# A change to a kernel

A Trainium2 kernel in Tile. Each change is traced through the code before it is run; then its result is given, and at the end why.

## The inputs

From the reference program:

~~~python
D_MODEL = 1024
BATCH = 1
SEQ = 512
DEPTH = 2
CHUNK = 64
N_MIXERS = 2
N_CONV_LAYERS = (DEPTH + 1) // 2
N_SSD_LAYERS = DEPTH // 2
N_MOD = 6
EPS = 1e-6
SC_WIDTH = 3
M_EXPAND = 2
M_D_INNER = M_EXPAND * D_MODEL
M_HEAD_DIM = 64
M_N_HEADS = M_D_INNER // M_HEAD_DIM
M_N_GROUPS = 8
M_HEADS_PER_GROUP = M_N_HEADS // M_N_GROUPS
M_D_STATE = 128
M_CONV_WIDTH = 4
M_CONV_DIM = M_D_INNER + 2 * M_N_GROUPS * M_D_STATE
M_IN_DIM = M_D_INNER + M_CONV_DIM + M_N_HEADS
SSD_CHUNK = CHUNK
D_FF = -(-8 * D_MODEL // (3 * 256)) * 256
kernel_name = "hybrid_shortconv_ssd_streaming_trunk"
_drawn_inputs = setup_inputs
def setup_inputs(seed: int = 0) -> dict:
    key = jax.random.key(seed)
    ks = jax.random.split(key, 20)
    f32 = jnp.float32
    nrm = lambda k, shape, scale: jax.random.normal(k, shape, f32) * scale
    dt_init = jnp.exp(jax.random.uniform(ks[11], (N_SSD_LAYERS, M_N_HEADS), f32,
                                         np.log(1e-3), np.log(1e-1)))
    return {
        "x": nrm(ks[0], (BATCH, SEQ, D_MODEL), 1.0),
        "c": nrm(ks[1], (BATCH, D_MODEL), 1.0),
        "ada_w": nrm(ks[2], (D_MODEL, DEPTH * N_MOD * D_MODEL), 0.5 * D_MODEL ** -0.5),
        "ada_b": nrm(ks[3], (DEPTH * N_MOD * D_MODEL,), 0.02),
        "norm_g": 1.0 + nrm(ks[4], (DEPTH, 4, D_MODEL), 0.02),
        "a_w_in": nrm(ks[5], (N_CONV_LAYERS, D_MODEL, 3 * D_MODEL), D_MODEL ** -0.5),
        "a_conv_w": nrm(ks[6], (N_CONV_LAYERS, SC_WIDTH, D_MODEL), SC_WIDTH ** -0.5),
        "a_w_out": nrm(ks[7], (N_CONV_LAYERS, D_MODEL, D_MODEL), D_MODEL ** -0.5),
        "m_w_in": nrm(ks[8], (N_SSD_LAYERS, D_MODEL, M_IN_DIM), D_MODEL ** -0.5),
        "m_conv_w": nrm(ks[9], (N_SSD_LAYERS, M_CONV_WIDTH, M_CONV_DIM), M_CONV_WIDTH ** -0.5),
        "m_conv_b": nrm(ks[10], (N_SSD_LAYERS, M_CONV_DIM), 0.02),
        "m_dt_bias": dt_init + jnp.log(-jnp.expm1(-dt_init)),
        "m_a_log": jnp.log(jax.random.uniform(ks[12], (N_SSD_LAYERS, M_N_HEADS), f32, 1.0, 16.0)),
        "m_d": 1.0 + nrm(ks[13], (N_SSD_LAYERS, M_N_HEADS), 0.1),
        "m_norm_g": 1.0 + nrm(ks[14], (N_SSD_LAYERS, M_D_INNER), 0.02),
        "m_w_out": nrm(ks[15], (N_SSD_LAYERS, M_D_INNER, D_MODEL), M_D_INNER ** -0.5),
        "f_w_in": nrm(ks[16], (DEPTH, D_MODEL, 2 * D_FF), D_MODEL ** -0.5),
        "f_w_out": nrm(ks[17], (DEPTH, D_FF, D_MODEL), D_FF ** -0.5),
    }
def setup_inputs(seed=0):
    import zlib
    import numpy as np
    out = dict(_drawn_inputs(seed))
    spreads = {}
    factors = {'norm_g': 2.715, 'm_conv_b': 8.0, 'm_d': 28.264, 'm_norm_g': 42.831}
    for name, (base, spread) in spreads.items():
        noise = np.random.default_rng([zlib.crc32(name.encode()), seed]).standard_normal(out[name].shape)
        drawn = base * np.exp(spread * noise) if base else spread * noise
        out[name] = __import__('jax').numpy.asarray(drawn.astype(out[name].dtype))
    for name, factor in factors.items():
        out[name] = (out[name] * factor).astype(out[name].dtype)
    return out
~~~

## The kernel

This version passes the check below. Parts that the changes do not touch are left out, as marked.

~~~python
from contextlib import ExitStack
import concourse.bass as bass
import concourse.tile as tile
from concourse import mybir
from concourse.masks import make_identity, make_upper_triangular
from concourse._compat import with_exitstack
F32 = mybir.dt.float32
F32R = mybir.dt.float32r
AF = mybir.ActivationFunctionType
ALU = mybir.AluOpType
AX = mybir.AxisListType
PSUM = bass.MemoryType.PSUM
DRAM = bass.MemoryType.DRAM
P = 128
T = 512
D = 1024
KD = D // P
DFF = 2816
NF = DFF // P
DIN = 2048
NH = 32
HD = 64
NG = 8
NCH = 4
EPS = 1e-6
PE_ENGINE = mybir.EngineType.PE
HALVES = (slice(0, 256), slice(256, 512))
FULL = slice(0, 512)
MUL, ADD, SUB = ALU.mult, ALU.add, ALU.subtract
# ... lines 30 to 36 left out
):
    nc = tc.nc
    dma = nc.sync.dma_start
    dma_s = nc.scalar.dma_start
    act, dve, pe, pool = nc.scalar, nc.vector, nc.tensor, nc.gpsimd
    consts = ctx.enter_context(tc.tile_pool(name="consts", bufs=1))
    ps = ctx.enter_context(tc.tile_pool(name="ps", bufs=4, space=PSUM))
    dram = ctx.enter_context(tc.tile_pool(name="dram", bufs=1, space=DRAM))
    tmp = ctx.enter_context(tc.tile_pool(name="tmp", bufs=4))
    wst_p = ctx.enter_context(tc.tile_pool(name="wst", bufs=2))
    whl_p = ctx.enter_context(tc.tile_pool(name="whl", bufs=4))
    hp = ctx.enter_context(tc.tile_pool(name="hp", bufs=1))
    def mm_ps(name):
        return ps.tile([P, T], F32, tag="mm", name=name, bufs=4)
    def aux_ps(name, shape=(P, T)):
        return ps.tile(list(shape), F32, tag="aux", name=name, bufs=4)
# ... lines 53 to 60 left out
    eps_t = consts.tile([P, 1], F32, name="eps")
    pool.memset(eps_t, EPS)
    cols1 = consts.tile([P, 112], F32, name="cols1")
    cols2 = consts.tile([P, P], F32, name="cols2")
    cols3 = consts.tile([P, P], F32, name="cols3")
    csil = consts.tile([P, KD], F32, name="csil")
    norm_c = cols1[:, 8:72]
    acw = cols1[:, 72:96]
    mng = cols1[:, 96:112]
    adab = cols2[:, 0:96]
    mcb = cols2[:, 96:128]
# ... lines 72 to 79 stand in the diff
        d_rows = stage[:16, 3, :].rearrange("p (a b) -> p a b", b=HD)
        d16 = stage[:16, 4, 0:2]
        dma_s(stage[0:16, 0, :], m_norm_g.rearrange("i (r p) -> (i r) p", p=P))
        dma_s(stage[:32, 1, :], m_conv_b.rearrange("i (r p) -> (i r) p", p=P))
        dma_s(stage[:, 2, :], m_conv_w.rearrange("i k (r p) -> (i k r) p", p=P))
        dma_s(d16, m_d.rearrange("i (r p) -> (i r) p", p=2))
# ... lines 86 to 95 stand in the diff
    xt = [hp.tile([P, D], F32, name=f"x{t}", tag=f"x{t}") for t in range(4)]
    blocks = consts.tile([P, P], F32, name="blocks")
    pick = consts.tile([P, 4], F32, name="pick")
    def row32():
        return tmp.tile([P, 32], F32, tag="row32", name="row32", bufs=3)
    def ada_units():
        unit = row32()
        dve.tensor_reduce(unit, ident.rearrange("p (g i) -> p i g", g=4), axis=AX.X, op=ADD)
        dve.tensor_copy(blocks.rearrange("p (c i) -> p c i", c=4), unit.unsqueeze(1).to_broadcast([P, 4, 32]))
        dve.tensor_reduce(pick, ident.rearrange("p (g i) -> p g i", g=4), axis=AX.X, op=ADD)
# ... lines 106 to 109 left out
    def ada_finish(sums, dst):
        pt = aux_ps("ada_ps")
        pe.matmul(pt[:, :32], blocks, sums, start=True, stop=True)
        own = row32()
# ... lines 114 to 116 left out
    def ada_madd(acc, w, k):
        if k == 0:
            dve.tensor_scalar(acc, w, csil[:, 0:1], None, MUL)
        else:
            dve.scalar_tensor_tensor(acc, w, csil[:, k:k + 1], acc, MUL, ADD)
    ada_p = []
    def ada_load(col0, kh):
        st = ada_p[0].tile([P, 2, 512], F32, tag="ada", name="ada_st")
        dma(st, ada_w[kh * 256:(kh + 1) * 256, col0:col0 + 512].rearrange("(k p) f -> p k f", p=P))
        return st
    def ada_set(col0):
        acc = ada_p[0].tile([P, 512], F32, tag="acc", name="ada_acc", bufs=2)
        for kh in range(4):
# ... lines 130 to 133 left out
    def ada_fin(col0, sums):
        q = col0 // P
        m = mods[:, q:q + 8]
        ada_finish(sums, m)
        dve.tensor_add(m, m, adab[:, q:q + 8])
        s, kind = divmod(q // 8, 3)
        if kind == 1:
            dve.scalar_tensor_tensor(acol[:, s * 8:s * 8 + 8], m, 1.0, ncol(s, 0, 0, 8), ADD, MUL)
        elif kind == 2:
            dve.tensor_mul(gcol[:, s * 8:s * 8 + 8], m, ncol(s, 1, 0, 8))
# ... lines 144 to 148 left out
        res = []
# ... lines 150 to 160 left out
        acc = ada_p[0].tile([P, 2, P], F32, tag="acc", name="ada0", bufs=2)
        m2 = mods[:, 0:16].rearrange("p (a b) -> p a b", b=8)[:, :, j]
        b2 = adab[:, 0:16].rearrange("p (a b) -> p a b", b=8)[:, :, j]
        pa = aux_ps("ada_pe")
# ... lines 165 to 179 left out
        sums = small(2)
# ... lines 181 to 188 left out
    def load_w(srcs, nk=KD, k0=0, later=None, into=None):
        st = wst_p.tile([P, 8, 256], F32, tag="wst", name="wst")
        o = 0
        for m, c0, n in srcs:
            dma(st[:, :nk, o:o + n], m[k0 * P:(k0 + nk) * P, c0:c0 + n].rearrange("(k p) f -> p k f", p=P))
            o += n
        res = [] if into is None else into
        for b in range(o // P):
            w = whl_p.tile([P, 2, 8, P], F32R, tag="whl", name="whl")
            sw = st[:, :nk, b * P:(b + 1) * P]
            if later is None:
                split_w(sw, w, nk)
            else:
                later.append((lambda sw=sw, w=w: act.copy(w[:, 0, :nk, :], sw),
                              lambda sw=sw, w=w: dve.tensor_tensor(w[:, 1, :nk, :], sw,
                                                                   w[:, 0, :nk, :].bitcast(F32), SUB)))
            res.append(w)
        return res
    def load_wo(m, hf, k0, nk, later=None):
        st = wst_p.tile([P, 4, T], F32, tag="wst", name="wsto")
        dma(st[:, :nk, :], m[k0 * P:(k0 + nk) * P, hf * T:(hf + 1) * T].rearrange("(k p) f -> p k f", p=P))
        res = []
        for k in range(0, nk, 2):
            w = whl_p.tile([P, 2, 2, T], F32R, tag="whl", name="whlo")
# ... lines 213 to 218 left out
    def load_lead(srcs, tile4, aside=False):
        if aside:
            halves = [ada_p[0].tile([P, 4, 256], F32, tag="ada", name="wst") for _ in range(2)]
        else:
            st = wst_p.tile([P, 8, 256], F32, tag="wst", name="wst")
            halves = [st[:, 0:4, :], st[:, 4:8, :]]
        o = 0
        for m, c0, n in srcs:
            src = m[:, c0:c0 + n].rearrange("(k p) f -> p k f", p=P)
            if aside:
                for i in range(2):
                    dma(halves[i][:, :, o:o + n], src[:, 4 * i:4 * i + 4, :])
            else:
                dma(st[:, :, o:o + n], src)
            o += n
            if o % P:
                dve.memset(st[:, :, o:o + P - o % P], 0.0)
                o += P - o % P
        res = []
        for b in range(o // P):
            parts = [tile4([P, 2, 4, P], F32R, "whl4") for _ in range(2)]
            for i, w in enumerate(parts):
                split_w(halves[i][:, :, b * P:(b + 1) * P], w, 4)
# ... lines 242 to 248 stand in the diff
        pe.matmul(dst, w_at(w, 1, kk), a[:, 0, sl], start=False, stop=stop)
    def mm_chunk(pst, w, h, sl=FULL, ks=range(KD)):
        for k in ks:
            mm3(pst[:, sl], w, k, h[k], sl, k == 0, k == KD - 1)
    def k_outer(pss, ws, h, sl, order=tuple(range(KD))):
        for k in order:
            for pst, w in zip(pss, ws):
                mm3(pst[:, sl], w, k, h[k], sl, k == order[0], k == order[-1])
    def in_chunk(w, h):
        pst = mm_ps("ip")
        mm_chunk(pst, w, h)
        return pst
    def h_tiles():
        return [hp.tile([P, 2, T], F32R, tag=f"h{j}", name=f"h{j}") for j in range(KD)]
    def rstd(ss, n=1):
        act.activation(ss, ss, AF.Sqrt, bias=eps_t, scale=1.0 / D)
        dve.reciprocal(ss, ss)
    def small(n):
        return tmp.tile([P, n], F32, tag=f"ss{n}", name="ss", bufs=8)
    gate_d = dram.tile([4, KD, P], F32, name="gate_d")
    def put_gates(s):
        pt = aux_ps("ggp")
        pe.transpose(pt[:KD, :P], gcol[:, s * KD:(s + 1) * KD], ident)
        gr = tmp.tile([P, P], F32, tag="gr", name="gr", bufs=1)[:KD, :]
        dve.tensor_copy(gr, pt[:KD, :P])
        dma(gate_d[s], gr)
    def make_gg(s, gg):
        gg = gg()
        dma(gg, gate_d[s].rearrange("j p -> (j p)").partition_broadcast(P))
        return gg
    def make_h(s, j, hj, src, sl):
# ... lines 280 to 285 left out
        return (value, lambda: act.activation(hj[:, 0, sl], src, AF.Identity, bias=mods[:, q:q + 1],
                                       scale=acol[:, s * 8 + j:s * 8 + j + 1]),
# ... lines 288 to 298 left out
m0_0 m1a_0 sq0_0 b1_0 yg0_0 m1b_0 m0_1 sq1_0 rt1_0 yg1_0 m1a_1 sq0_1 rc1_0 x0_0 m1b_1 b1_1 yg0_1
xs0_0 x1_0 m0_2 sq1_1 b3_0 rt1_1 yg1_1 xs1_0 m1a_2 rc1_1 x0_1 rt3_0 sq0_2 m1b_2 x1_1 xs0_1 rc3_0
yg0_2 m0_3 xs1_1 b3_1 xn1_0 rt3_1 b1_2 xn0_0 rc3_1 m1a_3 xn1_1 xn0_1 sq1_2 tr0_0 m1b_3 u0_0 yg1_2
hi0_0 sq0_3 tr0_1 lo0_0 u0_2 u0_1 yg0_3 hi0_1 hi0_2 lo0_1 sq1_3 lo0_2 k0_0 u0_3 tr0_2 rt1_2 yg1_3
hi0_3 u0_4 lo0_3 hi0_4 b1_3 k0_1 rc1_2 x0_2 rt1_3 tr0_3 u0_5 lo0_4 xs0_2 rc1_3 x0_3 hi0_5 k0_2 x1_2
xs0_3 x1_3 xs1_2 xs1_3 b3_2 b3_3 lo0_5 rt3_2 rt3_3 k0_3 rc3_2 u0_6 xn0_2 rc3_3 u0_7 xn0_3 xn1_2
hi0_6 xn1_3 k0_4 hi0_7 tr1_0 lo0_6 lo0_7 u1_0 u1_1 hi1_0 hi1_1 k0_5 lo1_0 tr1_1 lo1_1 u1_2 u1_3
hi1_2 hi1_3 lo1_2 k0_6 tr1_2 lo1_3 u1_4 hi1_4 u1_5 lo1_4 hi1_5 k0_7 tr1_3 lo1_5 u1_6 u1_7 hi1_6
# ... lines 307 to 313 stand in the diff
            for i, (k, wt, kk) in enumerate(ks):
                a = acts[i] if acts else get_act(k)
                for t in tiles:
                    tk = slice(t * P, (t + 1) * P)
                    pst = ys[hf][t]
                    pe.matmul(pst, a[:, 0, tk], wt[:, 0, kk, :], start=k == 0, stop=False)
                    pe.matmul(pst, a[:, 0, tk], wt[:, 1, kk, :], start=False, stop=False)
                    pe.matmul(pst, a[:, 1, tk], wt[:, 0, kk, :], start=False, stop=k == K - 1)
# ... lines 322 to 330 left out
        def by_row():
            ys[0] = [mk[0](f"y0{t}") for t in range(4)]
            ks, later, acts = [], [], []
# ... lines 334 to 347 left out
        class Boundary:
            def __init__(self, tail):
                self.tail = tail
                self.xn = [xn_tile() for _ in range(4)] if s < 3 else None
                self.st = [{} for _ in range(4)]
                self.yg, self.pt, self.u, self.acc = {}, {}, {}, {}
                self.h = h_tiles() if s < 3 else None
            def junk(self, t, hf):
                return self.xn[t][hf] if s < 3 else t2("junk")
            def cols(self, hf):
                return slice(hf * T, (hf + 1) * T)
            def m0(self, _, t):
                mm_tiles(0, self.tail[0], [t])
            def m1a(self, _, t):
# ... lines 362 to 383 stand in the diff
                c = self.cols(hf)
                dve.scalar_tensor_tensor(xt[t][:, c], self.yg[hf, t], self.st[t]["s1"], xt[t][:, c], MUL, ADD)
                if s == 3:
                    dma(out[0, t * P:(t + 1) * P, c], xt[t][:, c])
            def xs(self, hf, t):
                st = self.st[t]
                if hf == 0:
                    st["s4"] = small(2)
                src, ss = xt[t][:, self.cols(hf)], st["s4"][:, hf:hf + 1]
# ... lines 393 to 419 left out
            def u_(self, hi, j):
                u = self.u[hi, j] = tmp.tile([P, 256], F32, tag="uh", name="u", bufs=2)
                src = self.pt[hi, j // 2][:, j % 2 * 256:(j % 2 + 1) * 256]
# ... lines 423 to 428 left out
            def hi(self, hi, j):
                act.copy(self.h[j][:, 0, HALVES[hi]], self.u[hi, j])
            def lo(self, hi, j):
                sl = HALVES[hi]
                dve.tensor_tensor(self.h[j][:, 1, sl], self.u[hi, j], self.h[j][:, 0, sl].bitcast(F32), SUB)
            def k(self, hi, k):
                for i in range(6):
                    if hi == 0 and i == LATE and k < LATE:
                        continue
                    for kk in (range(LATE + 1) if hi == 0 and (i, k) == (LATE, LATE) else (k,)):
                        if kk == 0 and hi == 0:
                            self.acc[i] = mk[1 if i < 4 else 0]("li")
                        mm3(self.acc[i][:, HALVES[hi]], self.ws[i], kk, self.h[kk], HALVES[hi],
                            kk == 0, kk == KD - 1)
            def rest(self, i):
# ... lines 444 to 454 stand in the diff
                bd.ws = lead()
            with tc.manual_schedule(engines={PE_ENGINE, mybir.EngineType.Activation, mybir.EngineType.DVE}):
                if s == 3:
                    for t in range(4):
                        for step in "m0 sq0 b1 yg0 m1a m1b sq1 yg1 rt1 rc1 x0 x1".split():
                            bd.run(f"{step}_{t}")
                    return None
                for step in BOUNDARY:
                    bd.run(step)
                more = after()
            return bd.h, [bd.acc[i] for i in range(6)], bd.rest, more
        return by_row() if s == 2 else pieces(0), pieces(1), finish
    def out_finish(parts):
        first, second, finish = parts
        for part in (first, second):
            for _ in part:
                pass
        return finish()
    ada_sets = []
    for q0 in (16, 0 + 24, 8 + 24, 16 + 24, 48, 56, 64, 72, 80, 88):
        ada_sets += [q0 * P, q0 * P + 512]
    ada_open = []
    def ada_keep(col0, acc):
        if col0 % D == 0:
            ada_open.append((col0, row32()))
        ada_turn(acc, ada_open[-1][1][:, col0 % D // 32:col0 % D // 32 + 16])
    def ada_next(n):
        for _ in range(max(n, 1)):
            if ada_open and (not ada_sets or ada_sets[0] % D == 0):
                ada_fin(*ada_open.pop())
            if ada_sets and n:
                c0 = ada_sets.pop(0)
                ada_keep(c0, ada_set(c0))
    w_in0, w_out0 = a_w_in[0], a_w_out[0]
# ... lines 489 to 496 stand in the diff
            return gx.tile([P, D], F32, tag="gg", name="gg", bufs=1)
        def tile4(shape, dtype, name):
            return actp.tile(shape, dtype, tag="a", name=name)
        def xn_tile():
            xn = tile4([P, 2, T], F32, "xn")
            return xn[:, 0, :], xn[:, 1, :]
        h = [hp.tile([P, 2, T], F32R, tag=f"h{j}", name=f"h{j}") for j in range(4)]
        rows = actp.tile([P, 8, P], F32, tag="a", name="rows")
# ... lines 505 to 507 left out
        xn = [hp.tile([P, D], F32, tag=f"h{4 + t}", name=f"xn{t}") for t in range(4)]
        lead_src = {}
        xf2s = ([ada_p[0].tile([P, 2, T], F32, tag="ada", name="xf") for _ in range(3)]
                + [gx.tile([P, 2, T], F32, tag="gg", name="xf", bufs=1)])
        def lead_load(kp, step=2):
            st = lead_src[kp] = wst_p.tile([P, 2, 768], F32, tag="wst", name="wst_l")
# ... lines 514 to 520 left out
        lead = {}
        def lead_tiles(kp):
            lead[kp] = (whl_p.tile([P, 2, 2, T], F32R, tag="whl", name="whl_l"),
                        actp.tile([P, 2, 2, 256], F32R, tag="a", name="whl_b"))
# ... lines 525 to 542 left out
        def rows_root(t, acc, bias=eps_t):
# ... lines 544 to 562 left out
        with tc.manual_schedule(engines={PE_ENGINE, mybir.EngineType.SP, mybir.EngineType.Activation,
                                         mybir.EngineType.DVE}):
# ... lines 565 to 668 left out
                        ada_acc.append(ada_p[0].tile([P, 512], F32, tag="acc", name="ada_acc", bufs=2))
# ... lines 670 to 720 left out
        acts = []
        for jp in range(0, KD, 2):
# ... lines 723 to 742 left out
            if jp == 4:
                put_gates(0)
                gg = make_gg(0, gg_tile)
                vectors = other_vectors(actp.tile([P, 8, P], F32, tag="a", name="rows2"))
                next(vectors)
        next(vectors)
        def ffn_lead(i, tile4):
            w1 = f_w_in[i]
            return lambda: [w for c0 in (0, DFF, 256)
# ... lines 752 to 800 stand in the diff
        ysp = ph.enter_context(tc.tile_pool(name="ysp", bufs=5, reuse_waits="tile"))
        sp = core.enter_context(tc.tile_pool(name="sp", bufs=1, reuse_waits="tile"))
        cs_d = dram.tile([NH, T], F32, name="cs_d")
        ecs_d = dram.tile([NH, T], F32, name="ecs_d")
        rg_d = [dram.tile([NCH, P], F32, name=f"rg_d{g}") for g in range(NG)]
        dt_tok = consts.tile([P, NH, NCH], F32, name="dt_tok")
        cs_tok = consts.tile([P, NH, NCH], F32, name="cs_tok")
        dte_tok = consts.tile([P, NH, NCH], F32, name="dte_tok")
# ... lines 809 to 811 left out
        def st1(name, bufs=1, shape=(P, T)):
            return sp.tile(list(shape), F32, name=name, tag=name, bufs=bufs)
        def dt_raw(psd):
            raw = t2("raw")[:NH, :]
# ... lines 816 to 885 left out
            def __init__(self, g):
                self.g = g
                self.xs = [st1(f"xs{q}", 2) for q in range(2)]
                self.bt, self.ct = st1("bt", 2), st1("ct", 2)
                self.wx = self.wbc = None
# ... lines 891 to 1027 left out
        split = {}
# ... lines 1029 to 1031 left out
            a = ysp.tile([P, 2, T], F32R, tag="ys", name="ys")
# ... lines 1033 to 1044 left out
        with tc.manual_schedule(engines={PE_ENGINE, mybir.EngineType.Activation, mybir.EngineType.DVE}):
# ... lines 1046 to 1188 left out
        with tc.manual_schedule(engines={PE_ENGINE}):
            cur.scale_y()
            core.close()
            bp.append(ph.enter_context(tc.tile_pool(name="bp", bufs=13, reuse_waits="tile")))
            gg2.append(make_gg(2, lambda: tile4b([P, D], F32, "gg")))
            begun = out_finish(parts)
    def last_ffn(begun, pool):
        w1, w2 = f_w_in[1], f_w_out[1]
        h, lead_ps, rest, more = begun
        lo, hi = HALVES
        NG2 = NF // 2
        za, zb = [], []
        td = [dram.tile([P, 4, T], F32, name=f"td{g}") for g in range(NG2)]
        built = []
        def ff_pair(pss):
            a = pool.tile([P, 3, 256], F32, tag="za", name="za", bufs=NG2)
            b = pool.tile([P, 4, 256], F32, tag="zb", name="zb", bufs=NG2)
# ... lines 1206 to 1221 left out
            st = pool.tile([P, 4, T], F32, tag="tb", name="tb", bufs=2)
# ... lines 1223 to 1226 left out
        def build_sums(g):
            st = built[g]
            b12, b11, b22, b21 = (st[:, i, :] for i in range(4))
# ... lines 1230 to 1235 left out
        for f in range(0, NF, 2):
            g = f // 2
            if f == 0:
                with tc.manual_schedule(engines={PE_ENGINE}):
                    for i in (0, 2, 1, 3, 4, 5):
                        rest(i)
                pss = lead_ps[:4]
            elif f == 2:
# ... lines 1244 to 1249 stand in the diff
            ff_pair(pss)
            build_sums(g)
        build_store(NG2 - 1)
        def rows(g, b):
            return slice((2 * g + b) * P, (2 * g + b + 1) * P)
        def parts(src, dst):
            act.copy(dst[:, 0], src)
            dve.tensor_tensor(dst[:, 1], src, dst[:, 0].bitcast(F32), SUB)
        ring = [0]
        def wide(shape, dtype, name):
            ring[0] += 1
            if ring[0] % 2:
                return wst_p.tile(shape, dtype, tag="wst", name=name)
            return pool.tile(shape, dtype, tag="tb", name=name, bufs=2)
        def keep(name):
            return pool.tile([P, T], F32, tag="keep", name=name, bufs=6)
        def keep4(name):
            return pool.tile([P, T], F32R, tag="keep", name=name, bufs=6)
        raws, ready, a22s, w4s = {}, {}, [], []
        def load(i):
            b, g = divmod(i, NG2)
            full = wide([P, 8, 256], F32R, "a6")
# ... lines 1272 to 1280 left out
                r8 = hp.tile([P, 2, T], F32, tag=f"h{(2 * i + 1) % KD}", name="r8")
# ... lines 1282 to 1292 left out
            w8 = whl_p.tile([P, 2, 2, T], F32R, tag="whl", name="w8")
# ... lines 1294 to 1301 left out
                w4 = hp.tile([P, 2, T], F32R, tag=f"h{2 * i % KD}", name="w4")
# ... lines 1303 to 1310 left out
                a22 = pool.tile([P, 2, 256], F32R, tag="za", name="a22", bufs=NG2)
# ... lines 1312 to 1314 left out
                t4w = pool.tile([P, 2, T], F32R, tag="zb", name="w4", bufs=NG2)
# ... lines 1316 to 1318 left out
        def product(acc, a, w, first, ts=(0, 1)):
            for t in ts:
                sl = slice(t * P, (t + 1) * P)
                pe.matmul(acc[t], a[:, 0, sl], w[0], start=first, stop=False, skip_group_check=True)
                pe.matmul(acc[t], a[:, 0, sl], w[1], start=False, stop=False, skip_group_check=True)
                pe.matmul(acc[t], a[:, 1, sl], w[0], start=False, stop=True, skip_group_check=True)
        AHEAD = 4
        with tc.manual_schedule(engines={PE_ENGINE, mybir.EngineType.Activation, mybir.EngineType.DVE}):
            pa = [aux_ps("pa") for _ in range(2)]
            pb = [aux_ps("pb") for _ in range(2)]
            pz = [mm_ps("pz") for _ in range(2)]
# ... lines 1330 to 1408 left out
    with ExitStack() as ph:
        last_ffn(begun, ph.enter_context(tc.tile_pool(name="lf", bufs=1, reuse_waits="tile")))
# ... lines 1411 to 1413 left out
def kernel(**inputs):
# ... lines 1415 to 1421 left out
    for name in _INS:
        a = _np.ascontiguousarray(inputs[name])
        arrays[f"in_{name}_dram"] = a
        args.append(nc.dram_tensor(f"in_{name}_dram", a.shape, _mybir.dt.from_np(a.dtype), kind="ExternalInput").ap())
    for i, (shape, dtype) in enumerate(_OUTS):
        dt = _mybir.dt.from_np(_np.dtype(dtype))
        args.append(nc.dram_tensor(f"out_{i}_dram", shape, dt, kind="ExternalOutput").ap())
# ... lines 1429 to 1433 left out
~~~

## The check

Each version is built for the chip and then run in the instruction-level simulator with its race detector on. The run must end, and the outputs must be finite and agree with the reference within bounds. A version can fail by a data race, a semaphore race, a deadlock, NaN or inf, wrong values, a read of memory that it has not written, or a refusal by the build. The simulator fills memory that was never written with NaN and refuses most reads of bytes that still belong to an earlier tile. Tile gives a tile its slot at its first write; tiles of one tag take their slots in the order in which the code first writes them, while other ready work may be reordered; a deadlock over slots is found when the kernel is built.

## Change 1, to the kernel above

~~~diff
--- before.py
+++ after.py
@@ -72,8 +72,8 @@
     mcw = cols3
     dtb = consts.tile([NH, 1], F32, name="dtb")
     dcol = consts.tile([P, 16], F32, name="dcol")
-    def turned(rws, cls, n):
-        pt = aux_ps("ptr")
+    def turned(rws, cls, n, bank=aux_ps):
+        pt = bank("ptr")
         pe.transpose(pt[:, :n], rws[:n, :], ident[:n, :n])
         dve.tensor_copy(cls, pt[:, :n])
     def other_vectors(stage):
@@ -86,10 +86,10 @@
         yield
         dve.tensor_copy(d_rows, d16.unsqueeze(2).to_broadcast([16, 2, HD]))
         yield
-        turned(stage[:, 0, :], mng, 16)
-        turned(stage[:, 1, :], mcb, 32)
-        turned(stage[:, 2, :], cols3, P)
-        turned(d_rows.rearrange("p a b -> p (a b)"), dcol, 16)
+        turned(stage[:, 0, :], mng, 16, mm_ps)
+        turned(stage[:, 1, :], mcb, 32, mm_ps)
+        turned(stage[:, 2, :], cols3, P, mm_ps)
+        turned(d_rows.rearrange("p a b -> p (a b)"), dcol, 16, mm_ps)
     mods = consts.tile([P, 96], F32, name="mods")
     acol = consts.tile([P, 32], F32, name="acol")
     gcol = consts.tile([P, 32], F32, name="gcol")
@@ -242,7 +242,8 @@
             res.append(parts)
         return res
     def w_at(w, hl, kk):
-        return w[kk // 4][:, hl, kk % 4, :] if isinstance(w, list) else w[:, hl, kk, :]
+        n = w[0].shape[2] if isinstance(w, list) else KD
+        return w[kk // n][:, hl, kk % n, :] if isinstance(w, list) else w[:, hl, kk, :]
     def mm3(dst, w, kk, a, sl, start, stop):
         pe.matmul(dst, w_at(w, 0, kk), a[:, 0, sl], start=start, stop=False)
         pe.matmul(dst, w_at(w, 0, kk), a[:, 1, sl], start=False, stop=False)
@@ -307,7 +308,18 @@
 hi1_7 lo1_6 k1_0 lo1_7 k1_1
 """.split()
     LATE = 3
-    def out_begin(s, w, get_act, K, gg, xn_tile, first, lead, after):
+    STRASSEN_BOUNDARY = """
+ma0 ma1 sq0_0 c12_0 yg0_0 sq1_0 b1_0 yg1_0 rt1_0 rc1_0 x0_0 x1_0 xs0_0 xs1_0 b3_0 rt3_0 pb_0 sq0_1
+c12_1 yg0_1 sq1_1 b1_1 yg1_1 rt1_1 rc3_0 rc1_1 xn0_0 xn1_0 p4_0 x0_1 x1_1 xs0_1 d_0 xs1_1 b3_1
+c22_0 rt3_1 pb_1 c21_0 sq1_2 rc3_1 yg0_2 sq0_2 xn1_1 xn0_1 b1_2 yg1_2 rt1_2 tr0_0 d_1 tr0_1 u0_0
+rc1_2 p4_1 c22_1 u0_1 x0_2 hi0_0 hi0_1 lo0_0 sq1_3 lo0_1 u0_2 xs0_2 u0_3 tr0_2 hi0_2 k0_0 c21_1
+hi0_3 lo0_2 sq0_3 lo0_3 b1_3 yg0_3 u0_4 tr0_3 u0_5 yg1_3 k0_1 hi0_4 x1_2 hi0_5 rt1_3 lo0_4 xs1_2
+lo0_5 k0_2 rc1_3 u0_6 x0_3 hi0_6 x1_3 xs0_3 k0_3 lo0_6 b3_2 xs1_3 rt3_2 b3_3 rc3_2 u0_7 rt3_3
+xn0_2 xn1_2 rc3_3 hi0_7 xn1_3 xn0_3 k0_4 lo0_7 tr1_0 tr1_1 u1_0 k0_5 u1_1 hi1_0 hi1_1 lo1_0 lo1_1
+tr1_2 u1_2 k0_6 u1_3 hi1_2 hi1_3 lo1_2 lo1_3 u1_4 u1_5 tr1_3 hi1_4 k0_7 hi1_5 lo1_4 lo1_5 u1_6
+u1_7 hi1_6 k1_0 hi1_7 lo1_6 lo1_7 k1_1
+""".split()
+    def out_begin(s, w, get_act, K, gg, xn_tile, first, lead, after, own=None):
         ys = [None, None]
         mk = (mm_ps, aux_ps) if first == "mm" else (aux_ps, mm_ps)
         def mm_tiles(hf, ks, tiles, acts=None):
@@ -362,22 +374,26 @@
                 mm_tiles(1, self.tail[1][:2], [t])
             def m1b(self, _, t):
                 mm_tiles(1, self.tail[1][2:], [t])
+            def begins(self, t):
+                return 1 if own and t > 1 else 0
             def sq(self, hf, t):
                 st = self.st[t]
-                if hf == 0:
+                if hf == self.begins(t):
                     st["s2"] = small(2)
                 act.activation(self.junk(t, hf), ys[hf][t], AF.Square, accum_out=st["s2"][:, hf:hf + 1])
             def yg_(self, hf, t):
                 self.yg[hf, t] = t2("yg")
-                dve.tensor_mul(self.yg[hf, t], ys[hf][t], gg[0][:, self.cols(hf)])
+                dve.tensor_mul(self.yg[hf, t], ys[hf][t], gg[hf] if own else gg[0][:, self.cols(hf)])
             def b1(self, _, t):
                 st = self.st[t]
                 st["b1"] = small(1)
-                dve.tensor_scalar(st["b1"], st["s2"][:, 0:1], 1.0 / D, EPS, MUL, ADD)
+                q = self.begins(t)
+                dve.tensor_scalar(st["b1"], st["s2"][:, q:q + 1], 1.0 / D, EPS, MUL, ADD)
             def rt1(self, _, t):
                 st = self.st[t]
                 st["s1"] = small(1)
-                act.activation(st["s1"], st["s2"][:, 1:2], AF.Sqrt, bias=st["b1"], scale=1.0 / D)
+                q = 1 - self.begins(t)
+                act.activation(st["s1"], st["s2"][:, q:q + 1], AF.Sqrt, bias=st["b1"], scale=1.0 / D)
             def rc1(self, _, t):
                 dve.reciprocal(self.st[t]["s1"], self.st[t]["s1"])
             def x(self, hf, t):
@@ -444,11 +460,20 @@
                 for kk in range(2, KD):
                     mm3(self.acc[i][:, HALVES[1]], self.ws[i], kk, self.h[kk], HALVES[1], False, kk == KD - 1)
             def run(self, step):
+                if own and step in own:
+                    return own[step]()
                 name, i = step.split("_")
                 kind, n = (name, 0) if name in ("m0", "m1a", "m1b", "b1", "rt1", "rc1", "b3", "rt3", "rc3") \
                     else (name[:-1], int(name[-1]))
                 do = getattr(self, kind + ("_" if kind in ("yg", "xn", "u") else ""))
                 do(n, int(i))
+        if own:
+            ys = own["ys"]
+            bd = Boundary(None)
+            bd.ws = own["ws"]
+            for step in STRASSEN_BOUNDARY:
+                bd.run(step)
+            return bd.h, [bd.acc[i] for i in range(6)], bd.rest, after()
         def finish():
             bd = Boundary([load_wo(w, 0, K - 2, 2), load_wo(w, 1, K - 4, 4)])
             if s < 3:
@@ -489,8 +514,9 @@
     wm_in, wm_out = m_w_in[0], m_w_out[0]
     with ExitStack() as ph:
         ada_p.append(ph.enter_context(tc.tile_pool(name="adap", bufs=3, reuse_waits="tile")))
-        actp = ph.enter_context(tc.tile_pool(name="actp", bufs=22, reuse_waits="tile"))
-        gx = ph.enter_context(tc.tile_pool(name="gx", bufs=1, reuse_waits="tile"))
+        ph0 = ExitStack()
+        actp = ph0.enter_context(tc.tile_pool(name="actp", bufs=22, reuse_waits="tile"))
+        gx = ph0.enter_context(tc.tile_pool(name="gx", bufs=1, reuse_waits="tile"))
         def act_tile(name):
             return actp.tile([P, 2, T], F32R, tag="a", name=name)
         def gg_tile():
@@ -752,49 +778,349 @@
                             for w in load_lead([(w1, c0, 256)], tile4, (i, c0) == (0, 0))]
         def ffn_after(i):
             return lambda: load_w([(f_w_in[i], DFF + 256, 256)])
-        begun = out_finish(out_begin(0, w_out0, lambda k: acts[k], KD, [gg], xn_tile, "aux",
-                                     ffn_lead(0, tile4), ffn_after(0)))
-        def ffn(s, i, begun, act_tile, gg_tile, xn_tile, ada, gates, lead, after):
-            w1, w2 = f_w_in[i], f_w_out[i]
-            acts = []
+        conv_parts = out_begin(0, w_out0, lambda k: acts[k], KD, [gg], xn_tile, "aux",
+                               ffn_lead(0, tile4), ffn_after(0))
+        next(conv_parts[0])
+        list(vectors)
+        ada_next(1)
+        begun = out_finish(conv_parts)
+        ph0.close()
+        def first_ffn(begun, pool):
+            w1, w2 = f_w_in[0], f_w_out[0]
             h, lead_ps, rest, more = begun
-            def ff_act(psg, psu, f):
+            lo, hi = HALVES
+            NG2 = NF // 2
+            za, zb = [], []
+            td = [dram.tile([P, 4, T], F32, name=f"te{g}") for g in range(NG2)]
+            def silu(ps1):
                 g = t2("g")
-                act.activation(g, psg, AF.Silu)
-                dve.tensor_mul(g, psu, g)
-                a = act_tile(f"ff{f}")
-                act.copy(a[:, 0, :], g)
-                dve.tensor_tensor(a[:, 1, :], g, a[:, 0, :].bitcast(F32), SUB)
-                acts.append(a)
-            for f in range(0, NF, 2):
-                if f == 0:
-                    with tc.manual_schedule(engines={PE_ENGINE}):
-                        for i in (0, 2, 1, 3, 4, 5):
-                            rest(i)
-                    pss = lead_ps[:4]
-                elif f == 2:
-                    pss = lead_ps[4:] + [in_chunk(w, h) for w in more]
+                act.activation(g, ps1, AF.Silu)
+                return g
+            def open_pair():
+                za.append(pool.tile([P, 3, 256], F32, tag="za", name="za", bufs=NG2))
+                zb.append(pool.tile([P, 4, 256], F32, tag="zb", name="zb", bufs=NG2))
+            def up0(pu, g):
+                dve.tensor_mul(za[-1][:, 0, :], pu[:, lo], g[:, lo])
+                dve.tensor_mul(zb[-1][:, 1, :], pu[:, hi], g[:, hi])
+            def up1(pu, g):
+                a, b = za[-1], zb[-1]
+                dve.tensor_mul(b[:, 0:4:3, :], pu.rearrange("p (a f) -> p a f", a=2),
+                               g.rearrange("p (a f) -> p a f", a=2))
+                dve.tensor_tensor(a[:, 1, :], b[:, 1, :], b[:, 3, :], SUB)
+                dve.tensor_tensor(a[:, 2, :], a[:, 1, :], a[:, 0, :], SUB)
+                dve.tensor_tensor(b[:, 2, :], a[:, 2, :], b[:, 0, :], ADD)
+                dve.tensor_tensor(b[:, 1, :], a[:, 0, :], b[:, 1, :], SUB)
+            def sums_of(g):
+                st = pool.tile([P, 4, T], F32, tag="tb", name="tb", bufs=2)
+                w = w2[2 * g * P:(2 * g + 2) * P, :]
+                dma(st[:, 0:4:2, :], w[:, T:].rearrange("(a p) f -> p a f", p=P))
+                dma(st[:, 1:4:2, :], w[:, :T].rearrange("(a p) f -> p a f", p=P))
+                yield
+                b12, b11, b22, b21 = (st[:, i, :] for i in range(4))
+                dve.tensor_tensor(b11, b11, b12, ADD)
+                dve.tensor_tensor(b12, b12, b22, ADD)
+                dve.tensor_tensor(b22, b22, b11, ADD)
+                dve.tensor_tensor(b21, b21, b22, ADD)
+                dma(td[g], st)
+                yield
+            def ada_steps():
+                todo = [(c0, kh) for c0 in ada_sets[:-2] for kh in range(4)]
+                del ada_sets[:-2]
+                st = [ada_load(*todo[n]) for n in range(3)]
+                yield
+                for n, (c0, kh) in enumerate(todo):
+                    if kh == 2 and n > 3 and c0 % D == 0:
+                        ada_fin(*ada_open.pop(0))
+                    if kh == 0:
+                        acc = ada_p[0].tile([P, 512], F32, tag="acc", name="ada_acc", bufs=2)
+                    for k in range(2):
+                        ada_madd(acc, st[n][:, k, :], kh * 2 + k)
+                    if n + 3 < len(todo):
+                        st.append(ada_load(*todo[n + 3]))
+                    if kh == 3:
+                        ada_keep(c0, acc)
+                    yield
+                for _ in range(3):
+                    yield
+                ada_fin(*ada_open.pop())
+            class Queue:
+                def __init__(self):
+                    self.ada, self.sums, self.next_g = ada_steps(), [], 0
+                def load_sums(self):
+                    if self.next_g < NG2:
+                        t = sums_of(self.next_g)
+                        self.next_g += 1
+                        next(t)
+                        self.sums.append(t)
+                def step(self, n=1):
+                    for _ in range(n):
+                        next(self.ada, None)
+                def add(self):
+                    next(self.sums.pop(0))
+                    self.load_sums()
+            jobs = Queue()
+            wide_n = [0]
+            raws, ready = {}, {}
+            rows = lambda g, b: slice((2 * g + b) * P, (2 * g + b + 1) * P)
+            def in_place(w):
+                raw = w[:, 1].bitcast(F32)
+                act.copy(w[:, 0], raw)
+                dve.tensor_tensor(w[:, 1], raw, w[:, 0].bitcast(F32), SUB)
+            def copied(src, dst):
+                act.copy(dst[:, 0], src)
+                dve.tensor_tensor(dst[:, 1], src, dst[:, 0].bitcast(F32), SUB)
+            def wide():
+                wide_n[0] += 1
+                if wide_n[0] % 4 in (1, 2):
+                    return wst_p.tile([P, 8, 256], F32R, tag="wst", name="a6")
+                return pool.tile([P, 8, 256], F32R, tag="tb", name="a6", bufs=2)
+            r8s, last_w8 = {}, {}
+            def load_r8(i):
+                raw = hp.tile([P, 2, T], F32, tag=f"h{6 + i % 2}", name="r8")
+                dma(raw, w2[rows(i - NG2, 1), :].rearrange("p (a f) -> p a f", a=2))
+                return raw
+            def make_last(i):
+                last_w8[i] = []
+                for j in range(2):
+                    w = pool.tile([P, 2, T], F32R, tag="zb", name="w8h", bufs=NG2)
+                    copied(r8s[i][:, j, :], w)
+                    last_w8[i].append(w)
+            def load_out(i):
+                b, g = divmod(i, NG2)
+                if b == 0:
+                    raw = ada_p[0].tile([P, T], F32, tag="acc", name="r4", bufs=2)
+                    dma(raw, w2[rows(g, 0), :T])
+                    w8 = whl_p.tile([P, 2, 2, T], F32R, tag="whl", name="w8")
+                    dma(w8[:, 1].bitcast(F32), td[g][:, 1:3, :])
+                    raws[i] = raw, w8
                 else:
-                    pss = [in_chunk(w, h) for w in load_w([(w1, f * P, 256)]) + load_w([(w1, DFF + f * P, 256)])]
-                for b in range(2):
-                    ff_act(pss[b], pss[2 + b], f + b)
-                ada(f)
-                if f == 4:
-                    list(vectors)
-                if f == 18:
-                    for q in gates:
-                        put_gates(q)
-                    gg = make_gg(s, gg_tile)
-            return out_finish(out_begin(s, w2, lambda k: acts[k], NF, [gg], xn_tile, "aux", lead, after))
-        def ssd_lead():
-            return (load_lead([(wm_in, 6144, NH), (wm_in, DIN, P)], tile4)
-                    + load_lead([(wm_in, DIN + P, P), (wm_in, 2 * DIN, P)], tile4)
-                    + load_lead([(wm_in, 2 * DIN + D, P), (wm_in, 0, P)], tile4))
-        begun = ffn(1, 0, begun, act_tile, gg_tile, xn_tile,
-                    lambda f: ada_next((1, 1, 2, 2, 2, 1, 2, 1, 2, 0, 0)[f // 2]), (1, 2, 3),
-                    ssd_lead, lambda: load_w([(wm_in, P, P)]))
+                    raw = r8s[i] if i in r8s else load_r8(i)
+                    w48 = whl_p.tile([P, 2, 2, T], F32R, tag="whl", name="w48")
+                    dma(w48[:, 1].bitcast(F32), td[g][:, 0:4:3, :])
+                    raws[i] = raw, w48
+            def make_act(i):
+                b, g = divmod(i, NG2)
+                full = wide()
+                a6 = full[:, 0:6, :].rearrange("p (h a) f -> p h a f", h=2)
+                a22 = full[:, 6:8, :]
+                copied(zb[g][:, 0:3, :] if b else za[g], a6)
+                if b:
+                    copied(zb[g][:, 3, :], a22)
+                ready[i] = [a6, a22]
+            def make_w(i):
+                raw, w8 = raws.pop(i)
+                if i < NG2:
+                    if i < 3:
+                        w4 = ada_p[0].tile([P, 2, T], F32R, tag="ada", name="w4")
+                    else:
+                        w4 = hp.tile([P, 2, T], F32R, tag=f"h{i % 6}", name="w4")
+                    copied(raw, w4)
+                    in_place(w8)
+                    ready[i] += [[(w8[:, 0, j, :], w8[:, 1, j, :]) for j in range(2)],
+                                 (w4[:, 0, :], w4[:, 1, :])]
+                else:
+                    w4 = last_w8.get(i)
+                    if w4 is None:
+                        w4 = [hp.tile([P, 2, T], F32R, tag=f"h{2 * ((i - NG2) % 3) + j}", name="w8h")
+                              for j in range(2)]
+                        for j in range(2):
+                            copied(raw[:, j, :], w4[j])
+                    in_place(w8)
+                    ready[i] += [[(w4[j][:, 0, :], w4[j][:, 1, :]) for j in range(2)]]
+                    ready[i] += [(w8[:, 0, j, :], w8[:, 1, j, :]) for j in range(2)]
+            def product(acc, a, w, first=False, ts=(0, 1)):
+                for t in ts:
+                    sl = slice(t * P, (t + 1) * P)
+                    pe.matmul(acc[t], a[:, 0, sl], w[0], start=first, stop=False, skip_group_check=True)
+                    pe.matmul(acc[t], a[:, 0, sl], w[1], start=False, stop=False, skip_group_check=True)
+                    pe.matmul(acc[t], a[:, 1, sl], w[0], start=False, stop=True, skip_group_check=True)
+            leads, lead_raw = [], []
+            def load_ssd():
+                i = len(lead_raw)
+                c0, n = ((6144, NH), (DIN, P), (DIN + P, P), (2 * DIN, P), (2 * DIN + D, P), (0, P))[i]
+                if i < 3:
+                    st = ada_p[0].tile([P, KD, P], F32, tag="ada", name="wst")
+                else:
+                    st = pool.tile([P, KD, P], F32, tag="zb", name="wst", bufs=NG2)
+                if n < P:
+                    dve.memset(st[:, :, n:], 0.0)
+                dma(st[:, :, :n], wm_in[:, c0:c0 + n].rearrange("(k p) f -> p k f", p=P))
+                lead_raw.append(st)
+            def make_ssd():
+                i = len(leads)
+                nk = 3 if i < 3 else 4
+                res = []
+                for k0 in range(0, KD, nk):
+                    m = min(nk, KD - k0)
+                    w = pool.tile([P, 2, nk, P], F32R, tag="za" if i < 3 else "zb", name="whl4", bufs=NG2)
+                    copied(lead_raw[i][:, k0:k0 + m, :], w[:, :, :m, :])
+                    res.append(w)
+                leads.append(res)
+            with tc.manual_schedule(engines={PE_ENGINE, mybir.EngineType.Activation, mybir.EngineType.DVE}):
+                ws, splits = [], []
+                def load_pair(f):
+                    ws.clear()
+                    splits.clear()
+                    load_w([(w1, f * P, 256)], later=splits, into=ws)
+                    load_w([(w1, DFF + f * P, 256)], later=splits, into=ws)
+                def split(j):
+                    if splits:
+                        splits[j][0]()
+                        splits[j][1]()
+                jobs.step()
+                jobs.load_sums()
+                load_pair(4)
+                jobs.load_sums()
+                open_pair()
+                rest(0)
+                g0 = silu(lead_ps[0])
+                rest(2)
+                up0(lead_ps[2], g0)
+                rest(1)
+                g1 = silu(lead_ps[1])
+                split(0)
+                rest(3)
+                up1(lead_ps[3], g1)
+                jobs.step()
+                rest(4)
+                g0 = silu(lead_ps[4])
+                split(1)
+                rest(5)
+                g1 = silu(lead_ps[5])
+                jobs.step()
+                open_pair()
+                pu = in_chunk(more[0], h)
+                up0(pu, g0)
+                split(2)
+                jobs.add()
+                pu = in_chunk(more[1], h)
+                up1(pu, g1)
+                split(3)
+                jobs.step(2)
+                for g in range(2, NG2):
+                    now = list(ws)
+                    open_pair()
+                    last = g == NG2 - 1
+                    pss = [in_chunk(now[0], h)]
+                    if last:
+                        load_out(0)
+                        splits.clear()
+                    else:
+                        load_pair(2 * g + 2)
+                    gs = [silu(pss[0])]
+                    split(0)
+                    jobs.step()
+                    pss.append(in_chunk(now[1], h))
+                    if last:
+                        load_out(1)
+                        make_act(0)
+                    gs.append(silu(pss[1]))
+                    split(1)
+                    jobs.add()
+                    jobs.step()
+                    pss.append(in_chunk(now[2], h))
+                    if last:
+                        load_out(2)
+                        make_w(0)
+                        make_act(1)
+                    up0(pss[2], gs[0])
+                    split(2)
+                    jobs.step(2)
+                    if g == NG2 - 2:
+                        for q in (1, 2):
+                            put_gates(q)
+                    pss.append(in_chunk(now[3], h))
+                    if last:
+                        load_out(3)
+                        make_w(1)
+                    up1(pss[3], gs[1])
+                    split(3)
+                    jobs.step()
+                    if g == 6:
+                        jobs.add()
+                jobs.step(2)
+                assert not jobs.sums and next(jobs.ada, 0) == 0
+                pa = [aux_ps("pa") for _ in range(2)]
+                pb = [aux_ps("pb") for _ in range(2)]
+                pz = [mm_ps("pz") for _ in range(2)]
+                p4 = []
+                make_act(2)
+                make_w(2)
+                TAIL = 4
+                N2 = 2 * NG2
+                gg = []
+                for i in range(N2 - TAIL):
+                    a6, a22, w8, w4 = ready[i][:4]
+                    if i < NG2:
+                        product(pa, a6[:, :, 0, :], w4, i == 0)
+                        product(pb, a6[:, :, 2, :], w8[1], i == 0)
+                        product(pz, a6[:, :, 1, :], w8[0], i == 0)
+                    else:
+                        product(p4, a22, ready[i][4], i == NG2)
+                        product(pa, a6[:, :, 0, :], w8[0])
+                        product(pb, a6[:, :, 1, :], w4)
+                        product(pz, a6[:, :, 2, :], w8[1])
+                    if i == NG2 - 1:
+                        keep = [ada_p[0].tile([P, 2, T], F32, tag="ada", name=n) for n in ("np1", "nr1", "c22")]
+                        np1, nr1, c22 = ([k[:, t, :] for t in range(2)] for k in keep)
+                        for t in range(2):
+                            act.activation(np1[t], pa[t], AF.Copy, scale=-1.0)
+                        for t in range(2):
+                            dve.tensor_tensor(nr1[t], np1[t], pb[t], SUB)
+                        for t in range(2):
+                            act.copy(c22[t], pz[t])
+                        p4 = [mm_ps("p4") for _ in range(2)]
+                    del ready[i]
+                    if i + 4 < N2:
+                        load_out(i + 4)
+                    if i + 3 < N2 - 1:
+                        make_act(i + 3)
+                        make_w(i + 3)
+                    for q in (1, 2):
+                        if i == N2 - TAIL - q:
+                            make_last(N2 - q)
+                        if i == N2 - TAIL - q - 1:
+                            r8s[N2 - q] = load_r8(N2 - q)
+                    if i in (5, 7, 9, 13, 14, 15):
+                        make_ssd()
+                    if i in (3, 5, 7, 11, 12, 13):
+                        load_ssd()
+                    if i == NG2:
+                        for hf in range(2):
+                            gh = pool.tile([P, T], F32, tag="za", name="gg", bufs=NG2)
+                            dma(gh, gate_d[1].rearrange("j p -> (j p)")[hf * T:(hf + 1) * T].partition_broadcast(P))
+                            gg.append(gh)
+                make_act(N2 - 1)
+                make_w(N2 - 1)
+                act.activation(small(1), eps_t, AF.Sqrt)
+                tail = [ready[i] for i in range(N2 - TAIL, N2)]
+                def early(t):
+                    for a6, a22, w8, w4, w4t in tail:
+                        product(pa, a6[:, :, 0, :], w8[0], ts=(t,))
+                        product(pz, a6[:, :, 2, :], w8[1], ts=(t,))
+                def late_b(t):
+                    for a6, a22, w8, w4, w4t in tail:
+                        product(pb, a6[:, :, 1, :], w4, ts=(t,))
+                def late_4(t):
+                    for a6, a22, w8, w4, w4t in tail:
+                        product(p4, a22, w4t, ts=(t,))
+                own = {"ys": [[pa[0], pa[1], np1[0], np1[1]], [nr1[0], nr1[1], c22[0], c22[1]]], "ws": leads}
+                for t in range(2):
+                    own[f"ma{t}"] = lambda t=t: early(t)
+                    own[f"pb_{t}"] = lambda t=t: late_b(t)
+                    own[f"p4_{t}"] = lambda t=t: late_4(t)
+                    own[f"c12_{t}"] = lambda t=t: dve.tensor_tensor(nr1[t], nr1[t], pz[t], ADD)
+                    own[f"d_{t}"] = lambda t=t: dve.tensor_tensor(np1[t], pb[t], np1[t], SUB)
+                    own[f"c22_{t}"] = lambda t=t: dve.tensor_tensor(c22[t], c22[t], np1[t], SUB)
+                    own[f"c21_{t}"] = lambda t=t: dve.tensor_tensor(np1[t], np1[t], p4[t], ADD)
+                def xn_tile():
+                    xn = pool.tile([P, 2, T], F32, tag="zb", name="xn", bufs=NG2)
+                    return xn[:, 0, :], xn[:, 1, :]
+                return out_begin(1, None, None, N2, gg, xn_tile, "aux", None,
+                                 lambda: load_w([(wm_in, P, P)]), own)
+        begun = first_ffn(begun, ph.enter_context(tc.tile_pool(name="mf", bufs=1, reuse_waits="tile")))
         h, lead_ps, rest, wz1 = begun
-        assert not ada_sets and not ada_open
+        assert len(ada_sets) == 2 and not ada_open
     with ExitStack() as ph:
         core = ExitStack()
         yp = ph.enter_context(tc.tile_pool(name="yp", bufs=16, reuse_waits="tile"))
@@ -1244,6 +1570,19 @@
                 pss = lead_ps[4:] + [in_chunk(w, h) for w in more]
             else:
                 pss = [in_chunk(w, h) for w in load_w([(w1, f * P, 256)]) + load_w([(w1, DFF + f * P, 256)])]
+            if f == 4:
+                ada_units()
+            if f in (6, 12):
+                c0 = ada_sets.pop(0)
+                acc = pool.tile([P, T], F32, tag="keep", name="ada_acc", bufs=6)
+                for k in range(KD):
+                    st = pool.tile([P, T], F32, tag="keep", name="ada_st", bufs=6)
+                    dma(st, ada_w[k * P:(k + 1) * P, c0:c0 + 512])
+                    ada_madd(acc, st, k)
+                ada_keep(c0, acc)
+            if f == 16:
+                ada_fin(*ada_open.pop())
+                put_gates(3)
             build_load(g)
             if g:
                 build_store(g - 1)
~~~

### Trace

1. Hunks in order.
- `turned` takes a `bank`; `other_vectors` passes `mm_ps` for its four transposes.
- `w_at` divides by `w[0].shape[2]` for lists.
- `STRASSEN_BOUNDARY` and `own` are added to `out_begin`.
- `begins`, `sq`, `b1`, `rt1` and `yg_` pick the s2 column and the gg tile by `own`.
- `ph0` owns actp and gx.
- The generic `ffn` becomes `first_ffn`, with pool mf: za 11×3 KiB, zb 11×4 KiB, tb 2×8 KiB, DRAM te0..te10, and tags ada, acc, wst, whl and h0..h7 reused.
- `last_ffn` gains `ada_units`, two ada sets in tag keep, and `put_gates(3)`.

2. Banks before the conv boundary. `next(conv_parts[0])` may hold the four aux banks, since first is "aux". Does `list(vectors)` block? Its transposes now use mm. Does `ada_next(1)` call `ada_fin`, which takes `aux_ps`? Only if a set is open. The conv boundary needs the scale of q=32 and the passing code ran no `ada_next` between the conv parts and that boundary, so q=32 was already finished. Nothing is open. Part of this bookkeeping is left out.

3. Ada count. The old schedule popped 1+1+2+2+2+1+2+1+2=14 sets. After one pop 13 remain; `ada_sets[:-2]` gives 11, so 44 entries: second half of q=40, then 48..80. The generator yields 1+44+3=48 times and finishes on call 49. Calls: 5 in the prelude, 5 for each of g=2..10 (50), then 2 more. The assert holds. `put_gates(1)` and `put_gates(2)` come after call 44 (n=42); q=40 finishes at n=6 and q=64 at n=30. The last finish, q=80, is call 49. Closed.

4. Sums. Two `load_sums`, then `add` once in the prelude, nine times in the loop and once more at g=6: 11. `jobs.sums` is empty, and te10 is stored by g=10, before `load_out(10)`.

5. Algebra. Let A be the activations (token halves, chunk parity) and B the rows of w2. `up0` and `up1` give za=[A11, S, S-A11] with S=A21-A22, and zb=[A12, A11-A21, A12+S-A11, A22]. In `sums_of`, td=[B12+B22, B11+B12, B11+B12+B22, sum of all].
Phase one: pa=A11B11, pb=(S-A11)(B11+B12+B22), pz=S(B11+B12).
Phase two adds A12B21 to pa, (A11-A21)(B12+B22) to pb, (A12+S-A11)B22 to pz; p4=A22·(sum of all).
`c12`: -A11B11 - pb1 + pz = A11B12+A12B22. Correct.
`d`: pb+A11B11 = A21B11-A22(B11+B12+B22). `c22`: S(B11+B12)-d = A21B12+A22B22. `c21`: d+p4 = A21B11+A22B21. Both correct, and `ys` places them by token and column half.

6. Indices. For i≥11 `ready[i]` is [a6, a22, pair list, w48 j0, w48 j1]; j0 is td index 0 and j1 index 3, as `0:4:3` loads them. The tail unpacks five. For i<11 `td[g][:, 1:3, :]` gives w8[0]=B11+B12 and w8[1]=the three-term sum. Matches.

7. Starts. pa, pb and pz start at i=0, p4 at i=11, each in its own bank. Phase two adds with start=False. The Trainium skill ("PSUM — Partial Sum Buffer") says such a matmul accumulates where the bit is set and that ScalarE or VectorE accesses leave the bits alone, so the reads at i=10 do not disturb the sum.

8. za slots. `make_act(g)` frees za[g]. `make_ssd` at i=5,7,9 takes 3 each (9), gg takes 2 at i=11: exactly 11, all freed by `make_act(10)` at i=7. The nk=3 tile is 2·3·128·4=3072 bytes, the za size.

9. zb slots. Freed originals after `make_act(i+3)`: 4 at i=11, 6 at 13, 8 at 15, 9 at 16, 10 at 17. Live newcomers peak at 5 (i=13), 6 (i=14), 7 (i=15), 8 (i=16), 10 (i=17). They fit. The boundary wants 4 xn tiles beside 6 lead tiles. The four `w8h` tiles are read only as w8[0] and w8[1] in `early`, and ma0 and ma1 both precede sq0_0, the first xn write. Six plus four is ten. Closed.

10. h tags. `load_r8(20)` at i=15 takes h6 after `make_w(18)` read it; `load_r8(21)` at i=16 takes h7 after `make_w(19)`. w4 of 9 and 10 (h3, h4) are multiplied at i=9 and 10 before `make_w(12)` and `make_w(13)` retake them. `make_last(20)` at i=16 precedes `make_w(20)` at i=17; `make_last(21)` at i=17 precedes `make_w(21)`.

11. Other rings. `load_out(2)` needs the acc slot that `make_w(0)`, coded later, releases. The copies in `make_w(0)` do not depend on that DMA, and SP is not in the manual engines, so no cycle. Ada tag: w4 of 0..2, three raws, then np1, nr1, c22 at i=10, after `make_ssd` at i=9 freed the last raw. Wide: four slots, and act i+3 follows product i-1. In the prelude, `more` holds two whl slots, splits 0 and 1 take two, and splits 2 and 3 follow each `in_chunk`.

12. Boundary order. sq1_2 follows c22_0; yg0_2 and sq0_2 follow c21_0; sq1_3 follows c22_1; sq0_3 follows c21_1. `begins` picks column 1 for t>1, written first. xs0 precedes xs1 for all t. Each u waits on the lo two before it, already in order. mm: acc 0..2 take pz0, pz1, p4_0, freed by c12_0, c12_1, c21_0 before k0_0; acc 3 starts at k0_3, after c21_1. aux: tr0_0..tr0_2 take pa0, pa1, pb0; acc 4 takes pb1 after d_1, acc 5 the slot of tr0_0 after u0_1; tr0_3 follows u0_3. No cycle.

13. Old tiles under mf. The first za write may wait for lead tiles of actp. PE goes on through rest(5) without needing `up0` or a split, so those releases arrive.

14. Space. mf is 33+44+16=93 KiB against actp and gx at 88+4=92 KiB. The growth is 1 KiB; the total cannot be formed, since other allocations are left out.

15. `last_ffn`. The keep tag already has six 2 KiB slots; one acc and rotating stages fit. c0=88·128 is a multiple of 1024, so the first `ada_keep` opens the row and the second fills it; `ada_fin` runs at f=16, then `put_gates(3)`. The reader of `gate_d[3]` is in omitted lines; the call before `out_finish` of the SSD makes only gate 2.

16. Weighing. No fault closes in the printed lines. The riskiest accesses are the xn junk writes into zb slots held by `w8h`, closed by ma0 and ma1 standing first in the boundary. Remaining risks are the 1 KiB growth and the unseen gate-3 reader. The forecast is a pass.

Verdict before the run: it passes the check (chance of passing: 77 in 100).

### Result

The version passed the check. It also gave the right result on a Trainium2 chip.

## Why change 1 passed

A near version deadlocked:

~~~text
DeadlockException: Deadlock detected!
Tile ada_st_3869 (needed by I-3870, InstDMACopy from kernel.py::125) is waiting for a slot of tag 'ada' of pool 'adap' (bufs=3); all of that tag's slots are held by ada_st_3738, ada_st_3784, ada_st_3821.
Tile ada_acc_3866 (needed by I-3867, InstTensorScalarPtr from kernel.py::119) is waiting for a slot of tag 'acc' of pool 'adap' (bufs=2); all of that tag's slots are held by r4_3813, r4_3852.
Tile w8_3999 (needed by I-4000, InstDMACopy from kernel.py::881) is waiting for a slot of tag 'whl' of pool 'whl' (bufs=4); all of that tag's slots are held by w8_3815, w8_3854, w8_3898, w8_3941.
[cut]
~~~

From that version to this one (the hunks that bear on the fault; 8 others are left out):

~~~diff
--- before.py
+++ after.py
@@ -971,4 +982,5 @@
                 rest(3)
                 up1(lead_ps[3], g1)
+                jobs.step()
                 rest(4)
                 g0 = silu(lead_ps[4])
@@ -985,5 +997,5 @@
                 up1(pu, g1)
                 split(3)
-                jobs.step()
+                jobs.step(2)
                 for g in range(2, NG2):
                     now = list(ws)
@@ -1014,5 +1026,5 @@
                     up0(pss[2], gs[0])
                     split(2)
-                    jobs.step(2 - g % 2 + (g == 3))
+                    jobs.step(2)
                     if g == NG2 - 2:
                         for q in (1, 2):
~~~

It could most easily break in tag `acc` (`bufs=2`), shared by the ada accumulators and the `r4` tiles of `load_out(0)` and `load_out(1)` at g=10. Entry n of `ada_steps` runs on call n+2, and the last set opens its accumulator at n=40, call 42.

In this version `jobs.step` advances the generator 5 times in the prelude and 5 times per trip. Call 42 therefore falls in g=9 and the last entry, n=43, on call 45, before any `r4` exists.

The near version made 3 prelude calls and 37 over g=2..9, 40 in all. Call 42 was then the second step of g=10, after `load_out(1)`. That is the message: `ada_acc_3866` waits, the slots held by `r4_3813` and `r4_3852`. Only the copies in `make_w(0)` release the first `r4`. They stand later in the code, and ACT and DVE are under `tc.manual_schedule`, so DVE stops at the ada multiply. `ada_st_3869` is the load for n=43, held by the stages of n=40, 41 and 42; `w8_3999` is likely `load_out(4)`, downstream.

The deciding rule, slots in order of first write with DVE kept in code order, comes from the code and the message. `step()` after `up1`, `step(2)` after `split(3)` and `step(2)` in each trip prevent it.

The trace in hindsight. Step 3 came nearest: it counted calls (44 entries, finish on call 49) but used them only for the assert and the gates. Step 11 treated `acc` through `make_w(0)` and `load_out(2)` and never asked whether an ada accumulator is first written after the two `r4` tiles, the order on which the near version deadlocked. So the pass was reached without closing the main risk. Steps 8 to 10 and 12 hold on recount. The result settles the space doubt of step 14 and the reader of gate 3 in step 15. Steps 2, 14 and 15 rested partly on left-out lines; step 2 also inferred that q=32 was finished.

To carry over. When a paced generator and a later phase share a slot tag under a manual schedule, count the calls to find the trip of the generator's last first write, and check that it precedes the phase's tiles whose release stands later in the same engine's order.
